# A change to a kernel

A Trainium2 kernel in raw Bass. Each change is traced through the code before it is run; then its result is given, and at the end why.

## The inputs

From the reference program:

~~~python
D_MODEL = 1024
BATCH = 1
SEQ = 512
DEPTH = 2
DEC_BATCH = 8
DEC_SEQ = 8
PAST_LEN = 2048
PAGE_SIZE = 128
N_A = DEPTH // 2
N_B = DEPTH - N_A
CONV_WIDTH = 31
D_FF = 4 * D_MODEL
PLE_DIM = 256
N_HEADS = 8
QK_NOPE = 128
QK_ROPE = 64
V_HEAD = 128
KV_LORA = 512
Q_LORA = 768
ROPE_THETA = 10000.0
Q_BLOCK = 128
EPS = 1e-6
SM_SCALE = (QK_NOPE + QK_ROPE) ** -0.5
kernel_name = 'yoco_conformer_mla_decoder_step'
_drawn_inputs = setup_inputs
def setup_inputs(seed: int = 0) -> dict:
    key = jax.random.key(seed)
    ks = iter(jax.random.split(key, 48))
    def nrm(shape, scale):
        return jax.random.normal(next(ks), shape, jnp.float32) * scale
    def gain(shape):
        return 1.0 + nrm(shape, 0.05)
    n_pages = PAST_LEN // PAGE_SIZE
    n_used = DEC_BATCH * n_pages
    n_phys = n_used + n_used // 4
    page_table = jax.random.permutation(next(ks), n_phys)[:n_used].reshape(DEC_BATCH, n_pages).astype(jnp.int32)
    return {
        'x_prompt': nrm((BATCH, SEQ, D_MODEL), 1.0),
        'x_sample': nrm((DEC_BATCH, DEC_SEQ, D_MODEL), 1.0),
        'state_conv': nrm((N_A, DEC_BATCH, CONV_WIDTH - 1, D_MODEL), 1.0),
        'cache_kv_latent': nrm((n_phys, PAGE_SIZE, KV_LORA), 1.0),
        'cache_k_rope': nrm((n_phys, PAGE_SIZE, QK_ROPE), 1.0),
        'page_table': page_table,
        'p_prompt': nrm((DEPTH, BATCH, SEQ, PLE_DIM), 1.0),
        'p_sample': nrm((DEPTH, DEC_BATCH, DEC_SEQ, PLE_DIM), 1.0),
        'norm_mix_pre': gain((DEPTH, D_MODEL)),
        'norm_mix_post': gain((DEPTH, D_MODEL)),
        'norm_ff_pre': gain((DEPTH, D_MODEL)),
        'norm_ff_post': gain((DEPTH, D_MODEL)),
        'conv_pw1': nrm((N_A, D_MODEL, 2 * D_MODEL), D_MODEL ** -0.5),
        'conv_dw': nrm((N_A, CONV_WIDTH, D_MODEL), CONV_WIDTH ** -0.5),
        'conv_dw_bias': nrm((N_A, D_MODEL), 0.01),
        'conv_ln_g': gain((N_A, D_MODEL)),
        'conv_ln_b': nrm((N_A, D_MODEL), 0.01),
        'conv_pw2': nrm((N_A, D_MODEL, D_MODEL), D_MODEL ** -0.5),
        'kv_in_norm': gain((D_MODEL,)),
        'w_dkv': nrm((D_MODEL, KV_LORA + QK_ROPE), D_MODEL ** -0.5),
        'kv_norm': gain((KV_LORA,)),
        'w_uk': nrm((KV_LORA, N_HEADS, QK_NOPE), KV_LORA ** -0.5),
        'w_uv': nrm((KV_LORA, N_HEADS, V_HEAD), KV_LORA ** -0.5),
        'w_dq': nrm((N_B, D_MODEL, Q_LORA), D_MODEL ** -0.5),
        'q_norm': gain((N_B, Q_LORA)),
        'w_uq': nrm((N_B, Q_LORA, N_HEADS * (QK_NOPE + QK_ROPE)), Q_LORA ** -0.5),
        'w_o': nrm((N_B, N_HEADS * V_HEAD, D_MODEL), (N_HEADS * V_HEAD) ** -0.5),
        'w_up': nrm((DEPTH, D_MODEL, D_FF), D_MODEL ** -0.5),
        'w_down': nrm((DEPTH, D_FF, D_MODEL), D_FF ** -0.5),
        'ple_proj': nrm((DEPTH, PLE_DIM, D_MODEL), PLE_DIM ** -0.5),
        'ple_gate': nrm((DEPTH, D_MODEL, D_MODEL), D_MODEL ** -0.5),
    }
def setup_inputs(seed=0):
    import zlib
    import numpy as np
    out = dict(_drawn_inputs(seed))
    spreads = {}
    factors = {'conv_dw_bias': 2.947, 'conv_ln_b': 6.042}
    for name, (base, spread) in spreads.items():
        noise = np.random.default_rng([zlib.crc32(name.encode()), seed]).standard_normal(out[name].shape)
        drawn = base * np.exp(spread * noise) if base else spread * noise
        out[name] = __import__('jax').numpy.asarray(drawn.astype(out[name].dtype))
    for name, factor in factors.items():
        out[name] = (out[name] * factor).astype(out[name].dtype)
    return out
~~~

## The kernel

This version passes the check below. Parts that the changes do not touch are left out, as marked.

~~~python
from contextlib import ExitStack
import numpy as np
import concourse.bass as bass
from concourse import mybir
F32 = mybir.dt.float32
F32R = mybir.dt.float32r
I32 = mybir.dt.int32
ACT = mybir.ActivationFunctionType
ALU = mybir.AluOpType
AX = mybir.AxisListType
P = 128
D = 1024
KT = D // P
TP, TS = 512, 64
T = TP + TS
# ... lines 16 to 22 stand in the diff
NCH = FF // P // FC
PLE = 256
NH, DN, DR, DV = 8, 128, 64, 128
CL, QL = 512, 768
PAGES, PAGE = 16, 128
# ... lines 28 to 31 left out
SLOT = 4 * (CL + DR)
# ... lines 33 to 41 left out
PHASES = [("pw1", 8, KT, 2, 2), ("pw2", 4, KT, 2, 1), ("mlp0", 4 * NCH, 0, 0, 1), ("ple0", 1, 2, 8, 1),
          ("gate0", 4, KT, 2, 1), ("dkv", 3, KT, 2, (1, 1, 2)), ("dq", 3, KT, 2, 1),
          ("uq", 6, QL // P, 2, (2, 2, 2, 2, 4, 4)), ("kvh", 4, CL // P, 0, 2), ("cache", 32, 0, 0, 8), ("uv", 2, CL // P, 0, 1), ("wo", 4, KT, 2, 1),
          ("mlp1", 4 * NCH, 0, 0, 1), ("ple1", 1, 2, 8, 1), ("gate1", 4, KT, 2, 1)]
RAW0, DENSE0, UNIT0, UNITS = {}, {}, {}, {}
PARTS, KIND = [], []
_d = _u = 0
for _n, _s, _k, _t, _parts in PHASES:
    RAW0[_n], DENSE0[_n], UNIT0[_n] = len(PARTS), _d, _u
# ... lines 51 to 56 left out
STATS = [("x0", KT), ("lm", KT), ("lv", KT), ("y0", KT), ("x1", KT), ("m0", KT), ("x2", KT), ("ck", CL // P),
         ("cq", QL // P), ("y1", KT), ("x3", KT), ("m1", KT)]
NT = dict(STATS)
PAIRS = [(h, 2 * j + t) for j in range(4) for h in range(2) for t in range(2)]
def tiles_of(s):
    if s in ("y0", "y1", "ck", "cq"):
        return PAIRS[:2 * NT[s]]
    if s in ("x1", "x3"):
        return [(h, m) for m in range(KT) for h in range(2)]
    return [(h, m) for h in range(2) for m in range(NT[s])]
SUMS = [("x0", 0), ("x0", 1), ("lm", 0), ("lm", 1), ("lv", 0), ("lv", 1), ("y0", 0), ("y0", 1), ("x1", 0), ("x1", 1),
        ("m0", 0), ("m0", 1), ("x2", 0), ("x2", 1), ("ck", 0), ("ck", 1), ("cq", 0), ("cq", 1),
        ("y1", 0), ("y1", 1), ("x3", 0), ("x3", 1), ("m1", 0), ("m1", 1)]
# ... lines 70 to 96 left out
UP = 8
CHUNK = 24
def unit_of(st, h, m):
    u0 = UNIT0[EVACUATED[st]]
    if st in ("m0", "m1"):
        return u0 + CHUNK * (NCH - 1) + UP + 8 * (m // 4) + 4 * h + m % 4
    return u0 + 4 * (m // 2) + 2 * h + m % 2
def freed(u):
    return BANKS + u + 1
def decoder_step(nc, io):
    with ExitStack() as ctx:
# ... lines 108 to 111 left out
        bank = [ctx.enter_context(nc.psum_tensor(f"bank{i}", [P, 512], F32)) for i in range(8)]
# ... lines 113 to 115 left out
        Y = sb("Y", [P, KT, T])
# ... lines 117 to 119 left out
        acc, sq = sb("acc", [P, 2, H]), sb("sq", [P, 2, H])
        scaled, prod = sb("scaled", [P, 2, H]), sb("prod", [P, 2, H])
        root = sb("root", [P, 2, H])
# ... lines 123 to 127 left out
        S = sb("S", [P, 8064])
# ... lines 129 to 137 left out
        QR = S[:, 0:2304].rearrange("p (j t) -> p j t", j=4)
# ... lines 139 to 150 left out
        ukT = acc[:, :, :].rearrange("p a b -> p (a b)")[:, 0:TP]
        PB = [prod[:, :, :].rearrange("p a b -> p (a b)")[:, 0:TP],
              scaled[:, :, :].rearrange("p a b -> p (a b)")[:, 0:TP]]
        flat = {n: t[:, :, :].rearrange("p a b -> p (a b)") for n, t in
# ... lines 155 to 159 left out
        unit_done, bank_free = sem("unit_done"), sem("bank_free")
# ... lines 161 to 170 left out
        def half(t, m, h):
            return t[:, m, h * H:(h + 1) * H]
# ... lines 173 to 181 left out
        sw_sig, sw_lin, sw_val = sem("sw_sig"), sem("sw_lin"), sem("sw_val")
# ... lines 183 to 186 left out
        rope_in, rot_done, rope_step = sem("rope_in"), sem("rot_done"), sem("rope_step")
        kv_turned, kv_staged, kv_out, cs_done = sem("kv_turned"), sem("kv_staged"), sem("kv_out"), sem("cs_done")
# ... lines 189 to 201 left out
        SLABS = {n: s for n, s, *_ in PHASES}
# ... lines 203 to 215 left out
        v_mm, v_used, uk_mm, uk_used, ql_mm, ql_used = (sem("v_mm"), sem("v_used"), sem("uk_mm"), sem("uk_used"),
                                                        sem("ql_mm"), sem("ql_used"))
# ... lines 218 to 227 left out
        dve_step, dup_set, seen, qsr_zero = sem("dve_step"), sem("dup_set"), sem("seen"), sem("qsr_zero")
        qrs_mm, qrs_c, uv_mm, y_turned, y_copied_v, y_copied_a = (sem("qrs_mm"), sem("qrs_c"), sem("uv_mm"),
# ... lines 230 to 232 left out
        def cache_loads(sp):
            g0 = RAW0["cache"]
            with sp.Fori(0, NS) as i:
# ... lines 236 to 238 left out
                for j in range(RING):
# ... lines 240 to 243 left out
                    if j == 0:
                        sp.wait_ge(lo_done, DENSE0["kvh"] + 4)
# ... lines 246 to 255 left out
        def _(sp):
# ... lines 257 to 263 left out
            def free(g, i=0):
# ... lines 265 to 270 left out
                sp.wait_ge(lo_done, DENSE0[kind] + j + 1)
# ... lines 272 to 307 left out
            sp.dma_start(x_stage[0:TS], io["x_sample"].rearrange("s t c -> (s t) c")).then_inc(x_in, 16)
# ... lines 309 to 329 left out
            for j in range(3):
# ... lines 331 to 336 left out
                else:
                    for c in range(2):
                        sp.dma_start(slot(g, 0, KT * P).rearrange("p (k n) -> p k n", k=KT)[:, :, 64 * c:64 * c + 64],
                                     wk[:, :, CL:CL + DR]).then_inc(landed[g % RING], 16)
# ... lines 341 to 343 left out
            uq = io["w_uq"][0].rearrange("(k p) (h e) -> p k h e", p=P, h=NH)
# ... lines 345 to 369 left out
            dense("wo", io["w_o"][0], KT, 256)
            sp.wait_ge(a_lo, A("o", 1, NH - 1))
# ... lines 372 to 375 left out
        STAGES, GATHER = ("sq", "acc"), ("R2", "root")
        scratch = flat["acc"]
        NK, NKR = scratch[:, 0:32].rearrange("p (c t) -> p c t", c=4), scratch[0:DR, 32:40]
        SN, PN = scratch[0:64, 64:72], scratch[0:64, 72:80]
        TOP, NM, ALPHA, PSUMS, SUMQ = (scratch[0:64, 80 + 8 * k:88 + 8 * k] for k in range(5))
        QS = flat["prod"][:, 0:256].rearrange("p (c q) -> p c q", c=4)
        QSR = flat["prod"][:, 256:384].rearrange("p (r q) -> p r q", r=2)
# ... lines 383 to 389 stand in the diff
        floats = {"ple0": 2048, "ple1": 2048, "uq": 1536}
        def slab_size(d):
            g, k, j = dense_slabs[d]
            return 1024 if (k, j) == ("dkv", 2) else floats.get(k, 2048)
# ... lines 394 to 401 left out
        def used_at(d):
# ... lines 403 to 411 left out
            return unit_done, UNIT0[kind] + UNITS[kind] // SLABS[kind] * (j + 1)
        @block.scalar
        def _(act):
            def hi(d, i=None, per=16):
                s, v = landed_at(d)
                act.wait_ge(s, v if i is None else v + per * i)
                if d >= WRING:
                    s, v = used_at(d - WRING)
                    act.wait_ge(s, v if i is None else v + (16 if KIND[dense_slabs[d][0]][0] == "pw1" or d == 8
                                                            else CHUNK) * i)
                elif i is not None:
                    act.wait_ge(bank_free, BANKS + 16 * i)
                nc.scalar.activation(WH[:, d % WRING, 0:slab_size(d)], raw_of(d), ACT.Copy).then_inc(hi_done, 1)
            def square(st, h, m, src):
                before = prev(SQ, (st, h, m), 2)
                if before:
                    act.wait_ge(acc_done, ACC(*before))
                nc.scalar.activation(sq[:, SQ(st, h, m) % 2, :], src, ACT.Square).then_inc(sq_done, 1)
            def root_of(st, h):
                if st in SCALED_BY_INPUT:
                    act.wait_ge(row_step, ROW(st, h))
                    src = root[:, h, :]
# ... lines 434 to 444 left out
            def split(v, h, m, src):
                if v in read_before:
                    act.wait_ge(unit_done, unit_end(read_before[v], h))
                if v in ("g0", "g1"):
                    act.wait_ge(unit_done, UNIT0["mlp" + v[1]] + CHUNK * NCH)
                g = gain_of[v]
                if g:
                    nc.scalar.activation(half(AH, m, h), src, ACT.Copy, scale=gain(g, m)).then_inc(a_hi, 1)
                else:
                    nc.scalar.activation(half(AH, m, h), src, ACT.Copy).then_inc(a_hi, 1)
# ... lines 455 to 462 left out
            for name, n in GAINS:
                act.dma_start(flat["prod"][row:row + n, 0:P], vec[name].rearrange("(r c) -> r c", c=P)).then_inc(vecs, 16)
# ... lines 465 to 469 left out
            def turned_input(e):
                act.wait_ge(turned, e + 1)
                src = bank[4 + e % 4]
                if e < 17:
                    nc.scalar.activation(X[:, e // 2, TP:T], src[:, 0:TS], ACT.Copy).then_inc(unturned_a, 1)
# ... lines 475 to 500 left out
            def gates(m):
                for h in range(2):
                    act.wait_ge(bank_free, freed(4 * m + 2 * h + 1))
                    nc.scalar.activation(prod[:, h, :], prod[:, h, :], ACT.Sigmoid).then_inc(gate_sig, 1)
            def products(m):
                act.wait_ge(v_done, 3 * m + 6)
                for n in range(CWP):
                    c, k = CWV + n, (CWP - 1) * m + n - 1
                    dst = flat[STAGES[k % 2]] if n else flat[GATHER[m % 2]]
# ... lines 510 to 515 left out
                    nc.scalar.activation(dst[:, TP:T].rearrange("p (s t) -> p s t", s=NS),
# ... lines 517 to 541 left out
            hi(2)
            for m in range(KT):
                if m < KT - 1:
                    gates(m + 1)
                    hi(m + 3)
# ... lines 547 to 552 left out
            give_state(KT - 1)
            for h in range(2):
                for m in range(KT):
                    act.wait_ge(centred, KT * h + m + 1)
# ... lines 557 to 579 stand in the diff
                    for m in range(KT):
                        act.wait_ge(x_done, XU(st, h, m))
                        split(v, h, m, half(X, m, h))
            def mlp(layer):
                phase, v = f"mlp{layer}", f"g{layer}"
                d0, u0, stx = DENSE0[phase], UNIT0[phase], f"x{2 * layer + 1}"
                b0 = UP * NCH * layer
                with act.Fori(0, NCH) as i:
                    for j in range(4):
                        hi(d0 + j + 1, i)
                        if j == 3:
                            for h in range(2):
                                act.wait_ge(acc_done, SQ(stx, h, 0) - 2 + 2 * i)
                                act.wait_ge(ones_set, 3)
                                nc.scalar.activation(sq[:, SQ(stx, h, 0) % 2, :],
# ... lines 595 to 598 left out
                        for k in range(5):
# ... lines 600 to 604 left out
                            if k:
                                n, q = n - 1, k - 1
                                act.wait_ge(bank_free, freed(u0 + n) + CHUNK * i)
                                nc.scalar.activation(half(BH, 2 * j + q % 2, q // 2), prod[:, n % 2, :], ACT.Copy)\
# ... lines 609 to 611 left out
                for e in range(4):
                    kt, part = e // 2, e % 2
                    a, b = (0, TP) if part == 0 else (TP, T)
# ... lines 615 to 617 left out
                for h in range(2):
                    for m in range(KT):
                        act.wait_ge(bank_free, freed(unit_of(st, h, m)))
                        square(st, h, m, half(Y, m, h))
                    root_of(st, h)
                for h in range(2):
                    for m in range(KT):
                        act.wait_ge(x_done, XU(st, h, m))
                        split(v, h, m, half(X, m, h))
                hi(DENSE0[f"ple{layer}"] + 1)
                d0, u0 = DENSE0[f"gate{layer}"], UNIT0[f"gate{layer}"]
                for j in range(4):
                    if d0 + j + 1 < len(dense_slabs):
                        hi(d0 + j + 1)
                    for k in range(4):
                        n = 4 * j + k
                        act.wait_ge(unit_done, u0 + n + 1)
                        if n >= 2:
# ... lines 636 to 643 stand in the diff
                    act.wait_ge(xg_done, XG(0, h, m))
                    split("kv", h, m, half(X, m, h))
                    square("x2", h, m, half(X, m, h))
            hi_steps("dkv")
            for h in range(2):
                root_of("x2", h)
            for h in range(2):
                for m in range(KT):
                    split("mx", h, m, half(X, m, h))
            hi(DENSE0["dq"] + 1)
            for h, m in tiles_of("ck"):
                act.wait_ge(bank_free, freed(unit_of("ck", h, m)))
                square("ck", h, m, half(CK, m, h))
            hi(DENSE0["dq"] + 2)
# ... lines 658 to 663 left out
            hi(DENSE0["dq"] + 3)
            for h, m in tiles_of("cq"):
                act.wait_ge(bank_free, freed(unit_of("cq", h, m)))
                square("cq", h, m, half(Y, m, h))
            for h in range(2):
                root_of("cq", h)
            for h in range(2):
                for m in range(6):
                    act.wait_ge(sc_done, SC("cq", h, m))
                    split("cq", h, m, scaled[:, SC("cq", h, m) % 2, :])
            for j in range(6):
                hi(DENSE0["uq"] + j + 1)
# ... lines 676 to 681 left out
                nc.scalar.activation(kv_stage[0:n, 0:CL], bank[4][0:n, 0:CL], ACT.Copy).then_inc(kv_staged, 1)
                nc.scalar.activation(kv_stage[0:n, CL:CL + DR], bank[5][0:n, 0:DR], ACT.Copy).then_inc(kv_staged, 1)
                act.wait_ge(kv_staged, 2 * j + 2)
                for a, b, prompt, sample in ((0, CL, "new_kv_prompt", "new_kv_sample"),
                                             (CL, CL + DR, "new_kr_prompt", "new_kr_sample")):
# ... lines 687 to 733 left out
            pt(NH - 1, 3)
            head_out(NH - 1)
            def key(c, n):
# ... lines 737 to 739 left out
                dst, src = (BH[:, c, 0:TP], bank[4 + c][:, 0:TP]) if c < 4 else (BH[:, :, TP:T], rope_bank)
                nc.scalar.activation(dst, src, ACT.Copy).then_inc(key_hi, 1)
            def queries(i):
                act.wait_ge(new_in, 5 + 5 * i)
                act.wait_ge(score_mm, 1 + 4 * i)
                nc.scalar.activation(AH[:, 0:4, TP:T], QS, ACT.Copy).then_inc(q_hi, 1)
                nc.scalar.activation(AH[:, 4:6, TP:T], QSR, ACT.Copy).then_inc(q_hi, 1)
            def new_values(i):
                act.wait_ge(new_nat, 2 + i)
                nc.scalar.activation(NEWC, bank[4][0:TQ, 0:CL], ACT.Copy).then_inc(new_nat_c, 1)
# ... lines 750 to 782 left out
            hi(DENSE0["uv"])
            nc.scalar.activation(BH[:, :, 0:TP], QLAT[:, :, :], ACT.Copy).then_inc(b_hi, 1)
            for hd in range(NH):
                if hd % 4 == 0:
# ... lines 787 to 794 stand in the diff
                if b >= 2:
                    act.wait_ge(y_out[b % 2], 16 * (b // 2))
                nc.scalar.activation(yflat[0:n, (b % 2) * D:(b % 2) * D + 512], bank[4 + 2 * (b % 2)][0:n, 0:512],
                                     ACT.Copy).then_inc(y_copied_a, 1)
# ... lines 799 to 808 left out
        def _(pool):
            def lo(d, i=None):
                pool.wait_ge(hi_done, d + 1 + (0 if i is None else RING * i))
                n = slab_size(d)
                nc.gpsimd.tensor_tensor(WL[:, d % WRING, 0:n], raw_of(d), WH[:, d % WRING, 0:n].bitcast(F32),
                                        ALU.subtract).then_inc(lo_done, 1)
            def add(st, h, m):
                pool.wait_ge(sq_done, SQ(st, h, m))
                src = sq[:, SQ(st, h, m) % 2, :]
                if m == 0:
                    before = [k for k in SUMS[:SUMS.index((st, h))] if k[1] == h]
                    if before:
                        pool.wait_ge(rstd_done, RSTD(*before[-1]))
                    nc.gpsimd.tensor_copy(acc[:, h, :], src).then_inc(acc_done, 1)
                else:
                    pool.wait_ge(acc_done, ACC(st, h, m - 1))
                    nc.gpsimd.tensor_tensor(acc[:, h, :], acc[:, h, :], src, ALU.add).then_inc(acc_done, 1)
# ... lines 826 to 836 left out
            for s, n in ((bank_free, BANKS), (v_done, 3), (u_lo, 2), (key_lo, 5), (score_mm, 1), (new_nat, 1),
                         (lat_out, 1)):
                pool.sem_inc(s, n)
            lo(0)
            for h in range(2):
                for m in range(KT):
                    add("x0", h, m)
            lo(1)
            def gated_rows(m):
                pool.wait_ge(gate_sig, 2 * m + 1)
                nc.gpsimd.tensor_tensor(V[:, m, CW - 1:CW - 1 + H], scaled[:, 0, :], prod[:, 0, :], ALU.mult)\
                    .then_inc(v_done, 1)
                pool.wait_ge(gate_sig, 2 * m + 2)
                nc.gpsimd.tensor_tensor(V[:, m, CW - 1 + H:VP], scaled[:, 1, 0:TP - H], prod[:, 1, 0:TP - H],
                                        ALU.mult).then_inc(v_done, 1)
                nc.gpsimd.tensor_tensor(
                    V[:, m, VP:VW].rearrange("p (s c) -> p s c", s=NS)[:, :, CW - 1:VSQ],
                    scaled[:, 1, TP - H:H].rearrange("p (s c) -> p s c", s=NS),
                    prod[:, 1, TP - H:H].rearrange("p (s c) -> p s c", s=NS), ALU.mult).then_inc(v_done, 1)
            gated_rows(0)
            lo(2)
            for m in range(KT):
                if m < KT - 1:
                    gated_rows(m + 1)
                    lo(m + 3)
                z = flat[GATHER[m % 2]]
                for n in range(1, CWP):
                    k = (CWP - 1) * m + n - 1
                    pool.wait_ge(prod_done, 2 * (CWP * m + n + 1))
                    if n > 1:
                        pool.wait_ge(z_step, k)
                    nc.gpsimd.tensor_tensor(z, z, flat[STAGES[k % 2]], ALU.add).then_inc(z_step, 1)
# ... lines 869 to 880 stand in the diff
                for h in range(2):
                    pool.wait_ge(sc_done, SC(st, h, KT - 1))
                    nc.gpsimd.memset(Y[:, :, h * H:(h + 1) * H], 0.0).then_inc(y_zero, 1)
                    nc.gpsimd.memset(acc[:, h, :], 0.0).then_inc(acc_zero, 1)
            def mlp(layer):
                phase = f"mlp{layer}"
                d0, b0, stx = DENSE0[phase], UP * NCH * layer, f"x{2 * layer + 1}"
                pool.wait_ge(acc_zero, 2 * layer + 2)
                with pool.Fori(0, NCH) as i:
                    for j in range(4):
                        lo(d0 + j + 1, i)
                        if j == 3:
                            for h in range(2):
                                pool.wait_ge(sq_done, SQ(stx, h, 0) + 2 * i)
                                pool.wait_ge(acc_done, SQ(stx, h, 0) - 2 + 2 * i)
                                nc.gpsimd.tensor_tensor(acc[:, h, :], acc[:, h, :], sq[:, SQ(stx, h, 0) % 2, :], ALU.add)\
                                    .then_inc(acc_done, 1)
                        if j < 2:
                            for k in range(4):
                                n, h, m = 4 * j + k, k // 2, 2 * j + k % 2
                                pool.wait_ge(u_hi, b0 + n + 1 + UP * i)
                                nc.gpsimd.tensor_tensor(half(BL, m, h), prod[:, n % 2, :], half(BH, m, h).bitcast(F32),
                                                        ALU.subtract).then_inc(u_lo, 1)
                st = f"m{layer}"
                for h in range(2):
                    for m in range(KT):
                        add(st, h, m)
                for h in range(2):
                    for m in range(KT):
                        scale(st, h, m, half(Y, m, h))
                lo(DENSE0[f"ple{layer}"] + 1)
# ... lines 912 to 919 stand in the diff
                    add("x2", h, m)
            lo_steps("dkv")
            lo(DENSE0["dq"] + 1)
            for h, m in tiles_of("ck"):
                add("ck", h, m)
            lo(DENSE0["dq"] + 2)
# ... lines 926 to 928 left out
            lo(DENSE0["dq"] + 3)
            for h, m in tiles_of("cq"):
                add("cq", h, m)
            for h in range(2):
                for m in range(6):
                    scale("cq", h, m, half(Y, m, h))
            pool.wait_ge(ck_val, 8)
            nc.gpsimd.tensor_copy(CS[:, :, :], CK[:, :, TP:T]).then_inc(cs_done, 1)
# ... lines 937 to 944 stand in the diff
            steps = [0]
            def link(ins):
                steps[0] += 1
                ins.then_inc(dve_step, 1)
                dve.wait_ge(dve_step, steps[0])
            def lo(v, h, m, src):
                dve.wait_ge(a_hi, A(v, h, m))
                g = gain_of[v]
                if g:
                    nc.vector.scalar_tensor_tensor(out=half(AL, m, h), in0=src, scalar=gain(g, m),
                                                   in1=half(AH, m, h).bitcast(F32), op0=ALU.mult, op1=ALU.subtract)\
                        .then_inc(a_lo, 1)
                else:
                    nc.vector.tensor_tensor(half(AL, m, h), src, half(AH, m, h).bitcast(F32), ALU.subtract)\
                        .then_inc(a_lo, 1)
            def row(st, h):
# ... lines 961 to 966 left out
                nc.vector.tensor_tensor(root[:, h, :], bank[4 + h][:, 0:H], R2[:, h, :], ALU.mult).then_inc(row_step, 1)
            def rstd(st, h):
                dve.wait_ge(root_done, ROOT(st, h))
                if st in SCALED_BY_INPUT:
                    link(nc.vector.reciprocal(root[:, h, :], root[:, h, :]))
                    f = acc[:, h, :] if st in ("m0", "m1") else R1[:, h, :]
                    nc.vector.tensor_tensor(R2[:, h, :], root[:, h, :], f, ALU.mult).then_inc(rstd_done, 1)
                else:
                    r = R1 if st[0] == "x" else R2
                    nc.vector.reciprocal(r[:, h, :], root[:, h, :]).then_inc(rstd_done, 1)
            def update(st, h, post, v):
                for m in range(KT + 1):
                    if m < KT:
                        dve.wait_ge(sc_done, SC(st, h, m))
                        nc.vector.scalar_tensor_tensor(out=half(X, m, h), in0=scaled[:, SC(st, h, m) % 2, :],
                                                       scalar=gain(post, m), in1=half(X, m, h), op0=ALU.mult,
                                                       op1=ALU.add).then_inc(x_done, 1)
                    if m:
                        lo(v, h, m - 1, half(X, m - 1, h))
            def evacuate(phase, dst, units, done=0):
                for n, (h, m) in list(enumerate(units))[done:]:
                    u = UNIT0[phase] + n
                    dve.wait_ge(unit_done, u + 1)
                    nc.vector.tensor_copy(dst(h, m), bank[u % BANKS][:, 0:H]).then_inc(bank_free, 1)
            pairs = PAIRS
# ... lines 992 to 1001 left out
            def scaled_rows(m, h):
                for t, buf in enumerate((scaled, prod)):
# ... lines 1004 to 1007 left out
                    nc.vector.tensor_tensor(buf[:, h, :], bank[n][:, 0:H], R1[:, h, :], ALU.mult).then_inc(bank_free, 1)
            def convolve(m, parity):
                vm, ym = V[:, bass.ds(m, 1), :], Y[:, bass.ds(m, 1), :]
# ... lines 1011 to 1013 left out
                for c in range(CWV):
                    for part in range(2):
                        if part == 0:
                            dst, src = ym[:, 0, 0:TP], vm[:, 0, c:c + TP]
                        else:
                            dst = ym[:, 0, TP:T].rearrange("p (s t) -> p s t", s=NS)
                            src = vm[:, 0, VP:VW].rearrange("p (s c) -> p s c", s=NS)[:, :, c:c + TQ]
                        w = wm[:, 0, c:c + 1]
                        if c == 0:
                            nc.vector.tensor_scalar(dst, src, w, gm, ALU.mult, ALU.add).then_inc(conv_step, 1)
                        else:
                            dve.wait_ge(conv_step, 2 * c + part - 1 + 2 * CWV * m)
                            nc.vector.scalar_tensor_tensor(out=dst, in0=src, scalar=w, in1=dst, op0=ALU.mult,
                                                           op1=ALU.add).then_inc(conv_step, 1)
                dve.wait_ge(z_step, CWP - 1 + (CWP - 1) * m)
                dve.wait_ge(conv_step, 2 * CWV + 2 * CWV * m)
                nc.vector.tensor_tensor(ym[:, 0, :], ym[:, 0, :], flat[GATHER[parity]], ALU.add).then_inc(tile_done, 1)
# ... lines 1031 to 1033 left out
            for m in range(KT):
                lo("x0", 0, m, half(X, m, 0))
            dve.wait_ge(unturned_a, 8)
            for m in range(KT):
                lo("x0", 1, m, half(X, m, 1))
# ... lines 1039 to 1057 left out
                nc.vector.tensor_scalar(R2[:, h, :], bank[4 + h][:, 0:H], 1.0 / D, None, ALU.mult).then_inc(rstd_done, 1)
            for h in range(2):
                dve.wait_ge(rstd_done, RSTD("lm", h))
                for m in range(KT):
                    nc.vector.tensor_tensor(half(Y, m, h), half(Y, m, h), R2[:, h, :], ALU.subtract).then_inc(centred, 1)
            dve.wait_ge(centred, 16)
            for h in range(2):
                rstd("lv", h)
                for m in range(KT + 1):
                    if m < KT:
                        n, k = KT * h + m, SC("sw", h, m) % 2
                        dve.wait_ge(sw_sig, n + 1)
                        nc.vector.tensor_scalar(scaled[:, k, :], scaled[:, k, :], gain("ln_g", m), gain("ln_b", m),
                                                ALU.mult, ALU.add).then_inc(sw_lin, 1)
                        dve.wait_ge(sw_lin, n + 1)
                        nc.vector.tensor_tensor(prod[:, n % 2, :], prod[:, n % 2, :], scaled[:, k, :], ALU.mult)\
                            .then_inc(sw_val, 1)
                    if m:
                        lo("sw", h, m - 1, prod[:, (n if m == KT else n - 1) % 2, :])
            def after_mixer(phase, st, post, v, stx):
                evacuate(phase, lambda h, m: half(Y, m, h), pairs)
                for h in range(2):
                    rstd(st, h)
                    update(st, h, post, v)
            def mlp(layer):
                phase, v = f"mlp{layer}", f"g{layer}"
                u0, b0 = UNIT0[phase], UP * NCH * layer
                dve.wait_ge(y_zero, 2 * layer + 2)
                with dve.Fori(0, NCH) as i:
                    for n in range(UP):
                        dve.wait_ge(relu_done, b0 + n + 1 + UP * i)
                        dve.wait_ge(u_lo, b0 + n + 1 + UP * i)
                        nc.vector.tensor_tensor(prod[:, n % 2, :], scaled[:, n % 2, :], bank[(u0 + n) % BANKS][:, 0:H],
                                                ALU.mult).then_inc(bank_free, 1)
                    for n in range(UP, CHUNK):
# ... lines 1093 to 1095 left out
                        nc.vector.tensor_tensor(half(Y, m, h), half(Y, m, h), bank[(u0 + n) % BANKS][:, 0:H], ALU.add)\
                            .then_inc(bank_free, 1)
                for h in range(2):
                    rstd(f"x{2 * layer + 1}", h)
                for e in range(4):
                    kt, part = e // 2, e % 2
                    a, b = (0, TP) if part == 0 else (TP, T)
# ... lines 1103 to 1111 left out
                for h in range(2):
                    update(st, h, f"ff_post{layer}", v)
                    for m in range(KT):
                        u = up + 8 * h + m
                        dve.wait_ge(unit_done, u + 1)
                        nc.vector.tensor_copy(half(Y, m, h), bank[u % BANKS][:, 0:H]).then_inc(bank_free, 1)
                ug = UNIT0[f"gate{layer}"]
                for n, (h, m) in enumerate(GATE_ORDER):
                    u = ug + n
                    dve.wait_ge(sig_done, 16 * layer + n + 1)
                    nc.vector.tensor_tensor(scaled[:, n % 2, :], prod[:, n % 2, :], half(Y, m, h), ALU.mult)\
                        .then_inc(bank_free, 1)
                    dve.wait_ge(bank_free, freed(u))
# ... lines 1125 to 1137 left out
            dve.wait_ge(bank_free, freed(UNIT0["dkv"] + 9))
            link(nc.vector.tensor_tensor(KR, KR, r1, ALU.mult))
            for h in range(2):
                for m in range(KT):
                    lo("mx", h, m, half(X, m, h))
            evacuate("dq", lambda h, m: half(Y, m, h), pairs[:4])
# ... lines 1144 to 1147 left out
            evacuate("dq", lambda h, m: half(Y, m, h), pairs[:8], 4)
# ... lines 1149 to 1158 left out
            evacuate("dq", lambda h, m: half(Y, m, h), pairs[:12], 8)
# ... lines 1160 to 1163 left out
            for h in range(2):
                for m in range(6):
                    lo("cq", h, m, scaled[:, SC("cq", h, m) % 2, :])
            def rotate(n, t):
                dve.wait_ge(rot_done, n + 1)
                for b, c0, c1 in ((6, 0, TP), (7, TP, T)):
                    nc.vector.tensor_tensor(flat["prod"][:, c0:c1], bank[b][:, 0:c1 - c0], SIN[:, c0:c1], ALU.mult)\
                        .then_inc(rope_step, 1)
                nc.vector.tensor_tensor(t, t, COS, ALU.mult).then_inc(rope_step, 1)
                dve.wait_ge(rope_step, 4 * n + 3)
                nc.vector.tensor_tensor(t, t, flat["prod"][:, 0:T], ALU.add).then_inc(rope_step, 1)
                dve.wait_ge(rope_step, 4 * n + 4)
            dve.wait_ge(rope_in, 16)
            rotate(0, KR)
            for n, (h, m) in enumerate(pairs + pairs[:8]):
                u = UNIT0["uq"] + n
                dve.wait_ge(unit_done, u + 1)
                dst = half(Y, m, h) if n < 16 else half(QR, m, h)
                nc.vector.tensor_copy(dst, bank[u % BANKS][:, 0:H]).then_inc(bank_free, 1)
            dve.wait_ge(bank_free, freed(UNIT0["uq"] + 23))
            for j in range(4):
                rotate(1 + j, QR[:, j, :])
# ... lines 1186 to 1191 stand in the diff
            dve.wait_ge(consts, 48)
            dve.wait_ge(kv_out, 32 * 5)
            def head_values(hd):
                dve.wait_ge(v_mm, hd // 2 + 1)
                if hd:
                    dve.wait_ge(pv_mm, hd)
                for q in range(2):
                    nc.vector.tensor_copy(vn[:, 256 * q:256 * q + 256].rearrange("p (k v) -> p k v", k=2),
                                          bank[1 + q][:, 0:512].rearrange("p (k e v) -> p k e v", k=2, e=2)[:, :, hd % 2])\
# ... lines 1201 to 1208 stand in the diff
                nc.vector.tensor_copy(QLAT.rearrange("p c (s h t) -> p c s h t", s=NS, h=NH)[:, :, :, hd, :],
                                      bank[3][:, 0:256].rearrange("p (c s t) -> p c s t", c=4, s=NS))\
                    .then_inc(ql_used, 1)
            def top(hd, qb):
# ... lines 1213 to 1215 left out
                nc.vector.tensor_tensor(b[:, qb * P:(qb + 1) * P], b[:, qb * P:(qb + 1) * P], cmask, ALU.add)\
# ... lines 1217 to 1227 left out
                w = (qb + 1) * P
                nc.vector.tensor_scalar(PB[n % 2][:, 0:w], PB[n % 2][:, 0:w], tiny[:, c + 3:c + 4], None,
                                        ALU.mult).then_inc(p_ready, 1)
            def head_out(hd):
# ... lines 1232 to 1238 stand in the diff
                head_values(hd)
                top(hd, 1)
                norm(hd, 0)
                norm(hd, 1)
                top(hd, 2)
                if hd < NH - 1:
                    head_uk(hd + 1)
# ... lines 1246 to 1249 left out
                if hd < NH - 1:
                    head_latent(hd + 1)
                norm(hd, 3)
            head_out(NH - 1)
            dve.wait_ge(cs_done, 1)
            dve.wait_ge(ql_used, NH)
# ... lines 1256 to 1263 left out
            def queries(i):
                dve.wait_ge(q_hi, 2 + 2 * i)
                nc.vector.tensor_tensor(AL[:, 0:4, TP:T], QS, AH[:, 0:4, TP:T].bitcast(F32), ALU.subtract)\
                    .then_inc(q_lo, 1)
                nc.vector.tensor_tensor(AL[:, 4:6, TP:T], QSR, AH[:, 4:6, TP:T].bitcast(F32), ALU.subtract)\
                    .then_inc(q_lo, 1)
            def key(c, n):
                dve.wait_ge(key_hi, c + 1 + 5 * n)
                dst, part, src = (BL[:, c, 0:TP], BH[:, c, 0:TP], bank[4 + c][:, 0:TP]) if c < 4 else \
                    (BL[:, :, TP:T], BH[:, :, TP:T], rope_bank)
# ... lines 1274 to 1276 left out
            def new_top(i):
                dve.wait_ge(new_mm, 1 + i)
                step(nc.vector.tensor_tensor(SN, bank[3][0:64, 256:264], nmask, ALU.add))
# ... lines 1280 to 1308 left out
            def gain_output(j, i):
# ... lines 1310 to 1312 left out
                else:
                    dve.wait_ge(out_done, j + OUTS * i)
                    nc.vector.scalar_tensor_tensor(out=OUT, in0=OUT, scalar=col(ALPHA, j), in1=bank[2][0:64, :],
                                                   op0=ALU.mult, op1=ALU.add).then_inc(out_done, 1)
# ... lines 1317 to 1360 left out
        def _(pe):
# ... lines 1362 to 1371 left out
            def unit(u, d, kt, n, c, h, src, ready=None, i=None, per_iter=0, last_of_slab=False):
                b = bank[u % BANKS][:, 0:H]
                pe.wait_ge(bank_free, u + 1 if i is None else u + 1 + per_iter * i)
# ... lines 1375 to 1391 left out
            def product(phase, kt, n, tiles, v, src=None, after=()):
                u = UNIT0[phase]
                for j in range(SLABS[phase]):
# ... lines 1395 to 1398 left out
                    for h in range(2):
                        for t in range(nt):
# ... lines 1401 to 1404 left out
                            pe.wait_ge(bank_free, u + 1)
# ... lines 1406 to 1427 left out
                    ins = nc.tensor.transpose(dst[:, 0:NG], flat["prod"][0:NG, 0:P], ident[0:NG, 0:NG])
# ... lines 1429 to 1446 left out
            def pw1_units(m, parity, h):
                pe.wait_ge(lo_done, 1 + m)
                for t in range(2):
                    u = 2 * h + t
                    pe.wait_ge(bank_free, u + 1 + 4 * m)
# ... lines 1452 to 1505 left out
            def mlp(layer):
                phase = f"mlp{layer}"
                d0, u0, b0 = DENSE0[phase], UNIT0[phase], UP * NCH * layer
                with pe.Fori(0, NCH) as i:
                    n = 0
                    for j in range(4):
                        slab_ready(d0 + j, i)
                        for h in range(2):
                            for t in range(2 if j < 2 else 4):
                                pe.wait_ge(bank_free, u0 + n + 1 + CHUNK * i)
# ... lines 1516 to 1532 left out
                for e in range(4):
# ... lines 1534 to 1540 left out
                    else:
                        ins = nc.tensor.transpose(bank[7][:, 0:TS], p_stage[0:TS, 4, kt * P:(kt + 1) * P],
                                                  ident[0:TS, 0:TS])
# ... lines 1544 to 1556 left out
            def rot(n, t):
                if n:
                    pe.wait_ge(rope_step, 4 * n)
                nc.tensor.matmul(bank[6][:, 0:TP], ROT, t[:, 0:TP], start=True, stop=True)
                nc.tensor.matmul(bank[7][:, 0:TS], ROT, t[:, TP:T], start=True, stop=True).then_inc(rot_done, 1)
            pe.wait_ge(rope_in, 16)
            pe.wait_ge(dve_step, KR_STEP)
            rot(0, KR)
            u = UNIT0["uq"]
            for j in range(6):
                d = DENSE0["uq"] + j
                slab_ready(d)
                for h in range(2):
                    for t in range(2):
                        pe.wait_ge(bank_free, u + 1)
# ... lines 1572 to 1578 left out
                if j < 5:
                    t0, n = tokens[j]
                    pe.wait_ge(rope_step, 4)
                    pe.wait_ge(rstd_done, RSTD("cq", 1))
                    if j:
                        pe.wait_ge(kv_staged, 2 * j)
                    for c in range(4):
                        nc.tensor.transpose(bank[4][0:n, c * P:(c + 1) * P], CK[:, c, t0:t0 + n], ident[:, :])
# ... lines 1587 to 1603 stand in the diff
                w = head_slab(hd)[0]
                slab_ready(DENSE0["kvh"] + hd // 2)
                if hd:
                    pe.wait_ge(kvt_used, hd)
# ... lines 1608 to 1612 left out
            def pair_values(hd, q):
                w = head_slab(hd)[0]
                if hd and q == 0:
                    pe.wait_ge(v_used, 2 * hd)
                for kb in (2 * q, 2 * q + 1):
                    for k in range(4):
                        a = 1024 + k * 256
                        ins = three(bank[1 + q][:, (kb % 2) * 256:(kb % 2) * 256 + 256],
                                    (BH[:, k, kb * P:(kb + 1) * P], BL[:, k, kb * P:(kb + 1) * P]),
                                    (WH[:, w, a:a + 256], WL[:, w, a:a + 256]), k == 0, k == 3, None)
                if q == 1:
                    ins.then_inc(v_mm, 1)
            def head_uk(hd):
                raw = head_slab(hd)[1]
                if hd:
                    pe.wait_ge(ql_used, hd)
                for k in range(4):
                    a = k * 256 + hd % 2 * P
                    ins = nc.tensor.transpose(bank[3][:, k * P:(k + 1) * P], raw[:, a:a + P], ident[:, :])
                ins.then_inc(uk_mm, 1)
            def head_latent(hd):
                pe.wait_ge(uk_used, hd + 1)
                if hd % 2:
                    pe.sem_inc(pe_read_raw, 1)
                for c in range(4):
                    ins = nc.tensor.matmul(bank[3][:, c * TS:(c + 1) * TS], ukT[:, c * P:(c + 1) * P], Y[:, hd, TP:T],
                                           start=True, stop=True)
                ins.then_inc(ql_mm, 1)
            def head_scores(hd, qb):
# ... lines 1642 to 1649 left out
                nc.tensor.matmul(dst, Y[:, hd, q], kT[:, 0:w], start=True, stop=False)
                nc.tensor.matmul(dst, QR[r0:r0 + DR, hd // 2, q], KR[r0:r0 + DR, 0:w], start=False, stop=True)\
# ... lines 1652 to 1661 left out
            def head_out(hd):
                pe.wait_ge(pt_used, 4 * hd + 4)
                pe.wait_ge(v_used, 2 * hd + 2)
                if hd:
                    pe.wait_ge(a_lo, A("o", 0, hd - 1))
                for k in range(4):
# ... lines 1668 to 1678 stand in the diff
                if hd:
                    head_turn(hd - 1, 3)
                head_scores(hd, 1)
                if hd:
# ... lines 1683 to 1687 left out
                if more:
                    head_uk(hd + 1)
                head_turn(hd, 1)
                if pair:
                    pair_values(hd + 1, 0)
# ... lines 1693 to 1695 left out
                if pair:
                    pair_values(hd + 1, 1)
                head_turn(hd, 2)
            head_turn(NH - 1, 3)
            head_out(NH - 1)
            pe.wait_ge(a_lo, A("o", 0, NH - 1))
            pe.wait_ge(ql_used, NH)
            g0 = RAW0["cache"]
            def page_slab(j, c):
                src = RAW[:, (g0 + j) % RING]
                if c < 4:
                    for q in range(4):
                        ins = nc.tensor.transpose(bank[4 + c][:, q * P:(q + 1) * P],
                                                  src[:, q * CL + c * P:q * CL + (c + 1) * P], ident[:, :])
                else:
                    for q in range(2):
                        a = 4 * CL + q * P
# ... lines 1713 to 1812 left out
            pe.wait_ge(a_lo, A("o", 1, NH - 1))
# ... lines 1814 to 1833 left out
def shape_constants():
# ... lines 1835 to 1839 left out
    hd = DR // 2
# ... lines 1841 to 1843 left out
    c[:, 320:320 + T] = np.tile(np.cos(ang), (P // hd, 1))
    c[:, 896:896 + T] = np.tile(np.sin(ang), (P // hd, 1))
# ... lines 1846 to 1866 left out
~~~

## The check

Each version is built for the chip and then run in the instruction-level simulator with its race detector on. The run must end, and the outputs must be finite and agree with the reference within bounds. A version can fail by a data race, a semaphore race, a deadlock, NaN or inf, wrong values, a read of memory that it has not written, or a refusal by the build. The simulator fills memory that was never written with NaN and refuses most reads of bytes that still belong to an earlier tile.

## Change 1, to the kernel above

~~~diff
--- before.py
+++ after.py
@@ -16,7 +16,7 @@
 H = T // 2
 NS, TQ = 8, 8
 CW = 31
-CWV = 21
+CWV = 20
 CWP = CW - CWV
 FF = 4 * D
 FC = 4
@@ -383,7 +383,7 @@
         NEWC, NPT = flat["sq"][0:TQ, 0:CL], flat["root"][0:TQ, 0:64]
         SP = flat["scaled"][0:64, 0:512]
         rope_bank = bank[3][:, 0:256].rearrange("p (a b) -> p a b", a=4)
-        DUP = flat["sq"][:, 0:256].rearrange("p (e c) -> p e c", e=2)
+        DUP = flat["root"][:, 0:256].rearrange("p (e c) -> p e c", e=2)
         def col(t, j):
             return t[:, j:j + 1]
         dense_slabs = [(g, k, j) for g, (k, j) in enumerate(KIND) if k != "cache"]
@@ -557,23 +557,29 @@
                     square("lv", h, m, half(Y, m, h))
             for h in range(2):
                 root_of("lv", h)
-            for h in range(2):
-                for m in range(KT):
-                    n = KT * h + m
+            for n in range(2 * KT + 1):
+                if n < 2 * KT:
+                    h, m = divmod(n, KT)
                     act.wait_ge(sc_done, SC("sw", h, m))
                     if n >= 2:
                         act.wait_ge(a_lo, A("x0", 1, KT - 1) + n - 1)
                     nc.scalar.activation(prod[:, n % 2, :], scaled[:, SC("sw", h, m) % 2, :], ACT.Sigmoid,
                                          bias=gain("ln_b", m), scale=gain("ln_g", m)).then_inc(sw_sig, 1)
-                    act.wait_ge(sw_val, n + 1)
-                    split("sw", h, m, prod[:, n % 2, :])
-            def hi_steps(phase, done=0):
-                for j in range(done, SLABS[phase]):
+                if n:
+                    h, m = divmod(n - 1, KT)
+                    act.wait_ge(sw_val, n)
+                    split("sw", h, m, prod[:, (n - 1) % 2, :])
+            def hi_steps(phase):
+                for j in range(SLABS[phase]):
                     hi(DENSE0[phase] + j + 1)
-            def after_mixer(st, v):
-                for h, m in PAIRS:
-                    act.wait_ge(bank_free, freed(unit_of(st, h, m)))
-                    square(st, h, m, half(Y, m, h))
+            def after_mixer(phase, st, v, done=0):
+                for j in range(5):
+                    if done <= j < 4:
+                        hi(DENSE0[phase] + j + 1)
+                    if j:
+                        for h, m in PAIRS[4 * j - 4:4 * j]:
+                            act.wait_ge(bank_free, freed(unit_of(st, h, m)))
+                            square(st, h, m, half(Y, m, h))
                 for h in range(2):
                     root_of(st, h)
                 for h in range(2):
@@ -636,8 +642,7 @@
                             act.wait_ge(bank_free, freed(u0 + n - 2))
                         nc.scalar.activation(prod[:, n % 2, :], bank[(u0 + n) % BANKS][:, 0:H], ACT.Sigmoid)\
                             .then_inc(sig_done, 1)
-            hi_steps("pw2", 1)
-            after_mixer("y0", "ff0")
+            after_mixer("pw2", "y0", "ff0", 1)
             mlp(0)
             for h in range(2):
                 for m in range(KT):
@@ -787,8 +792,7 @@
                     hi(DENSE0["uv"] + hd // 4 + 1)
                 act.wait_ge(uv_mm, hd + 1)
                 nc.scalar.activation(AH[:, hd, TP:T], bank[hd % 4][:, 0:TS], ACT.Copy).then_inc(a_hi, 1)
-            hi_steps("wo")
-            after_mixer("y1", "ff1")
+            after_mixer("wo", "y1", "ff1")
             mlp(1)
             for b, (t0, n) in enumerate(tokens):
                 act.wait_ge(y_turned, 2 * b + 1)
@@ -869,12 +873,16 @@
             for h in range(2):
                 for m in range(KT):
                     scale("sw", h, m, half(Y, m, h))
-            def lo_steps(phase, done=0):
-                for j in range(done, SLABS[phase]):
+            def lo_steps(phase):
+                for j in range(SLABS[phase]):
                     lo(DENSE0[phase] + j + 1)
-            def after_mixer(st, stx):
-                for h, m in PAIRS:
-                    add(st, h, m)
+            def after_mixer(phase, st, done=0):
+                for j in range(5):
+                    if done <= j < 4:
+                        lo(DENSE0[phase] + j + 1)
+                    if j:
+                        for h, m in PAIRS[4 * j - 4:4 * j]:
+                            add(st, h, m)
                 for h in range(2):
                     for m in range(KT):
                         scale(st, h, m, half(Y, m, h))
@@ -912,8 +920,7 @@
                 for j in range(4):
                     if DENSE0[f"gate{layer}"] + j + 1 < len(dense_slabs):
                         lo(DENSE0[f"gate{layer}"] + j + 1)
-            lo_steps("pw2", 1)
-            after_mixer("y0", "x1")
+            after_mixer("pw2", "y0", 1)
             mlp(0)
             for h in range(2):
                 for m in range(KT):
@@ -937,8 +944,7 @@
             lo_steps("uq")
             lo_steps("kvh")
             lo_steps("uv")
-            lo_steps("wo")
-            after_mixer("y1", "x3")
+            after_mixer("wo", "y1")
             mlp(1)
         @block.vector
         def _(dve):
@@ -1186,6 +1192,8 @@
             for e in range(2):
                 for r in range(2):
                     nc.vector.tensor_copy(DUP[:, e, DR * r:DR * r + DR], ident[:, DR * e:DR * e + DR]).then_inc(dup_set, 1)
+            dve.wait_ge(uk_mm, 1)
+            nc.vector.tensor_copy(ukT, bank[3][:, 0:CL]).then_inc(uk_used, 1)
             dve.wait_ge(qrs_mm, 1)
             nc.vector.tensor_copy(QRS.rearrange("p (s h t) -> p h s t", s=NS, h=NH),
                                   bank[5][:, 0:512].rearrange("p (h s t) -> p h s t", s=NS, h=NH)).then_inc(qrs_c, 1)
@@ -1201,8 +1209,7 @@
                         .then_inc(v_used, 1)
             def head_uk(hd):
                 dve.wait_ge(uk_mm, hd + 1)
-                if hd:
-                    dve.wait_ge(ql_mm, hd)
+                dve.wait_ge(ql_mm, hd)
                 nc.vector.tensor_copy(ukT, bank[3][:, 0:CL]).then_inc(uk_used, 1)
             def head_latent(hd):
                 dve.wait_ge(ql_mm, hd + 1)
@@ -1232,7 +1239,6 @@
                 dve.wait_ge(a_hi, A("o", 0, hd))
                 nc.vector.tensor_tensor(AL[:, hd, 0:TP], bank[7][:, 0:TP], AH[:, hd, 0:TP].bitcast(F32), ALU.subtract)\
                     .then_inc(a_lo, 1)
-            head_uk(0)
             head_latent(0)
             for hd in range(NH):
                 top(hd, 0)
@@ -1587,17 +1593,6 @@
                     nc.tensor.transpose(bank[5][0:n, 0:DR], KR[0:DR, t0:t0 + n], ident[0:DR, 0:DR])\
                         .then_inc(kv_turned, 1)
             pe.wait_ge(bank_free, freed(u - 1))
-            for j in range(4):
-                rot(1 + j, QR[:, j, :])
-            pe.wait_ge(rope_step, 20)
-            pe.wait_ge(kv_staged, 10)
-            pe.wait_ge(dup_set, 4)
-            for h in range(NH):
-                e = h % 2
-                ins = nc.tensor.matmul(bank[5][:, h * TS:(h + 1) * TS], DUP[:, e, :],
-                                       QR[:, h // 2, TP:T], start=True, stop=True)
-            ins.then_inc(qrs_mm, 1)
-            pe.wait_ge(qrs_c, 1)
             def head_slab(hd):
                 return (DENSE0["kvh"] + hd // 2) % WRING, RAW[:, (RAW0["kvh"] + hd // 2) % RING]
             def head_keys(hd):
@@ -1668,11 +1663,24 @@
                     ins = nc.tensor.matmul(bank[7][:, k * P:TP], vn[:, k * P:(k + 1) * P], PT[:, k, k * P:TP],
                                            start=k == 0, stop=k == 3)
                 ins.then_inc(pv_mm, 1)
+            rot(1, QR[:, 0, :])
             head_keys(0)
+            rot(2, QR[:, 1, :])
             head_uk(0)
-            for q in range(2):
-                pair_values(0, q)
+            pair_values(0, 0)
+            rot(3, QR[:, 2, :])
+            pair_values(0, 1)
+            rot(4, QR[:, 3, :])
+            pe.wait_ge(rope_step, 20)
+            pe.wait_ge(kv_staged, 10)
+            pe.wait_ge(dup_set, 4)
+            for h in range(NH):
+                e = h % 2
+                ins = nc.tensor.matmul(bank[5][:, h * TS:(h + 1) * TS], DUP[:, e, :],
+                                       QR[:, h // 2, TP:T], start=True, stop=True)
+            ins.then_inc(qrs_mm, 1)
             head_latent(0)
+            pe.wait_ge(qrs_c, 1)
             for hd in range(NH):
                 more, pair = hd < NH - 1, hd % 2 == 1 and hd < NH - 1
                 head_scores(hd, 0)
~~~

### Trace

1. The hunks in order.
 - `CWV` 21 to 20, so `CWP` goes from 10 to 11: the tap split between VectorE and ScalarE/GpSimd.
 - `DUP` moves from `flat["sq"]` to `flat["root"]`, floats 0 to 255.
 - ScalarE swish loop: skewed by one, with sigmoid n issued before split n-1.
 - ScalarE and GpSimd `after_mixer`: `hi`/`lo` slab steps interleaved with squares/adds, four PAIRS at a time; `hi_steps`/`lo_steps` lose `done`.
 - VectorE: the first `ukT` copy moves ahead of the `qrs_mm` wait; `head_uk(0)` is removed.
 - TensorE: rotations are interleaved with `head_keys(0)`, `head_uk(0)` and `pair_values(0, q)`; the qrs matmuls follow; the `qrs_c` wait comes after `head_latent(0)`.

2. `CWV`. VectorE waits use `2 * c + part - 1 + 2 * CWV * m` and `z_step` at `CWP - 1 + (CWP - 1) * m`. With `CWP - 1` = 10, GpSimd runs n = 1..10, k = 10m + n - 1, and posts 10 increments per m, so VectorE waits for 10, 20, ..., 80. `prod_done` is waited at `2 * (CWP * m + n + 1)`: m = 0, n = 1 gives 4; m = 7, n = 10 gives 176, which is 8 * 11 * 2. ScalarE takes `c = CWV + n` for n = 0..10, taps 20 to 30, while VectorE takes 0 to 19. All 31 taps are covered once.

3. Does any parity depend on `CWP`? `STAGES[k % 2]` has k = 10m + n - 1. The first k of m is 10m, even; formerly it was 9m, whose parity alternated. GpSimd uses `flat[STAGES[k % 2]]` with the same k as ScalarE, and both loops over m are Python loops. `GATHER[m % 2]` does not change. The reuse waits in ScalarE's `products` are left out; the expressions printed beside them use `CWP` symbolically. GpSimd waits for `z_step` k only when n > 1; for n = 1 it touches the other z, so no chain is needed. VectorE's loop has `convolve(m, parity)` with `bass.ds(m, 1)`, multiplied through `2 * CWV * m`, independent of the odd or even count. Consistent where printed.

4. The swish skew. ScalarE n = 0: waits `sc_done` for SW 0, writes `prod[0]`, `sw_sig` 1. n = 1: waits `sc_done` for SW 1, writes `prod[1]`, then waits `sw_val` 1 and splits `prod[0]`. n = 2: waits `a_lo` at base + 1 and overwrites `prod[0]`. Must split 0 on ScalarE and lo 0 on VectorE be finished? lo 0 waits `a_hi` of split 0 and reads `prod[0]`, then posts `a_lo`; the wait for base + n - 1 = base + 1 therefore covers both.

5. Does that wait deadlock with VectorE? VectorE at m = 0 waits `sw_sig` 1 and posts `sw_val` 1, then at m = 1 waits `sw_sig` 2, computes, and does lo 0. ScalarE has issued sigmoid 1 before split 0, so `sw_sig` 2 arrives. At n = 2 ScalarE needs lo 0, which follows VectorE's m = 1 and split 0, both available. At the h boundary VectorE runs m = 8: lo for m = 7, which is n = 7, before starting n = 8. ScalarE n = 8 waits `a_lo` base + 7, which is lo 0..6, done after m = 7. ScalarE then splits 7, VectorE does lo 7 and then `rstd("lv", 1)`; its `root_of` was issued before this loop. At n = 8 ScalarE waits `sc_done` of SW(h=1, 0), from GpSimd `scale`, which needs `rstd_done` for lv, h = 1, from VectorE.

6. So the question is whether ScalarE n = 8 stands ahead of something VectorE needs for `rstd("lv", 1)`. The skewed loop issues, in iteration n = 8: wait `sc_done` SC("sw",1,0), sigmoid 8, then split 7. VectorE, in h = 0, at m = KT runs `lo("sw", 0, 7, ...)`, which begins with `dve.wait_ge(a_hi, A(v, h, m))`, the increment of split 7. Only after that does VectorE enter h = 1 and execute `rstd("lv", 1)`, which posts `rstd_done`.

7. What does GpSimd `scale("sw", 1, 0, ...)` need? Its body is left out. It multiplies `half(Y, m, h)` by a per-token row into `scaled` and posts `sc_done`. The row for "lv" is produced by `nc.vector.reciprocal(r[:, h, :], root[:, h, :]).then_inc(rstd_done, 1)`, where "lv" starts with "l", so r is R2 and half 1 is written only in `rstd("lv", 1)`. Before then `R2[:, 1, :]` holds the "lm" mean. A correct passing `scale` must wait for that reciprocal: any version without it would race with VectorE's write, and this version's parent passes the race detector. The old order split n = 7 before waiting for SC at n = 8, so the parent had no cycle.

8. The cycle by numbers: ScalarE at n = 8 waits `sc_done` for SW 8; GpSimd waits for `rstd_done` RSTD("lv", 1); VectorE waits `a_hi` for split 7; split 7 sits behind ScalarE's n = 8 wait on its in-order queue. Could another instruction give split 7? It is issued only by `if n:` at n = 8, after the sigmoid. Could VectorE's reciprocal for h = 1 be issued earlier? `rstd("lv", h)` is the first line of each h iteration, so no. Values are exact thresholds; no later increments can fill them. The four instructions wait on one another on every schedule.

9. `after_mixer`. ScalarE j = 0: `hi` of slab 0 or nothing with `done` = 1; j = 1: `hi` slab 1, then squares for PAIRS 0..3, evacuated by VectorE after units 0..3. GpSimd has the matching order. `PAIRS[12:16]` is taken at j = 4. `hi(d)` with d+1 needs slab d - 1 or so used, which depends on TensorE units whose banks VectorE frees without ScalarE; TensorE runs on. For "pw2" the argument `1` keeps slab 0 skipped, as `hi_steps("pw2", 1)` did. Nothing here closes a cycle by the printed lines.

10. `DUP` in `root`: `root` last holds the "cq" values, which VectorE's `rstd` reads earlier; `PN`-style users and `NPT` in `root` come in the cache phase. Other uses of `root` between are in left-out lines, as are those of `sq`.

11. Head order: VectorE rotates 1..4, copies DUP, then waits `uk_mm` 1. TensorE issues `rot(1)`, which waits `rope_step` 4; `head_keys(0)`; `rot(2)` waits 8, and so on. VectorE needs only `rot_done`, so the chain advances. `uk_mm` 1 comes before `rot(3)`; `ukT` in `acc` is then written, `uk_used` 1. The qrs matmuls post `qrs_mm`, then `head_latent(0)` waits `uk_used` 1, available. `head_uk(1)` waits `uk_mm` 2 and `ql_mm` 1. Whether `head_keys(0)` writes bank 6 or 7 is left out; this would be a later matter.

12. Weighing: the convolution counts agree and the attention reorder hangs together where printed. The swish skew closes a four-way wait at the change of half, n = 8, early in the program and on every schedule. The only unseen link is `scale`'s wait for the lv row, which is forced by the R2 write. The forecast is a deadlock there.

Verdict before the run: it deadlocks (chance of passing: 6 in 100).

### Result

The version deadlocked.

~~~text
DeadlockException: Deadlock detected!
simulate(): machine quiescent with 52 timeline(s) still parked — deadlock:
  core 0 I-1222: parked on SemWait { wait: SyncWait { sync_type: semaphore, id: 125, ant_name: Some("sc_done"), wait_mode: sem_ge_imm, wait_value: Some(9), wait_reg: None }, receive_overhead_ns: 4 }
  core 0 I-126: parked on SemWait { wait: SyncWait { sync_type: semaphore, id: 105, ant_name: Some("lo_done"), wait_mode: sem_ge_reg, wait_value: None, wait_reg: Some("SP_tmp_123") }, receive_overhead_ns: 0 }
  core 0 I-3269: parked on SemWait { wait: SyncWait { sync_type: semaphore, id: 120, ant_name: Some("rstd_done"), wait_mode: sem_ge_imm, wait_value: Some(6), wait_reg: None }, receive_overhead_ns: 8 }
  core 0 I-5484: parked on SemWait { wait: SyncWait { sync_type: semaphore, id: 122, ant_name: Some("a_hi"), wait_mode: sem_ge_imm, wait_value: Some(24), wait_reg: None }, receive_overhead_ns: 7 }
[cut]
~~~

## Trying a fix

Steps 6 to 8 name the cycle. `sc_done` 9 is the wait before sigmoid 8, `a_hi` 24 is split 7 (16 for x0 plus 8), and `rstd_done` 6 is lv's second half; the message is cut. The repair must issue split 7 before that `sc_done` wait, while keeping the skew.

~~~diff
--- before.py
+++ after.py
@@ -558,16 +558,16 @@
             for h in range(2):
                 root_of("lv", h)
-            for n in range(2 * KT + 1):
-                if n < 2 * KT:
-                    h, m = divmod(n, KT)
-                    act.wait_ge(sc_done, SC("sw", h, m))
-                    if n >= 2:
-                        act.wait_ge(a_lo, A("x0", 1, KT - 1) + n - 1)
-                    nc.scalar.activation(prod[:, n % 2, :], scaled[:, SC("sw", h, m) % 2, :], ACT.Sigmoid,
-                                         bias=gain("ln_b", m), scale=gain("ln_g", m)).then_inc(sw_sig, 1)
-                if n:
-                    h, m = divmod(n - 1, KT)
-                    act.wait_ge(sw_val, n)
-                    split("sw", h, m, prod[:, (n - 1) % 2, :])
+            for h in range(2):
+                for m in range(KT + 1):
+                    n = KT * h + m
+                    if m < KT:
+                        act.wait_ge(sc_done, SC("sw", h, m))
+                        if n >= 2:
+                            act.wait_ge(a_lo, A("x0", 1, KT - 1) + n - 1)
+                        nc.scalar.activation(prod[:, n % 2, :], scaled[:, SC("sw", h, m) % 2, :], ACT.Sigmoid,
+                                             bias=gain("ln_b", m), scale=gain("ln_g", m)).then_inc(sw_sig, 1)
+                    if m:
+                        act.wait_ge(sw_val, n)
+                        split("sw", h, m - 1, prod[:, (n - 1) % 2, :])
             def hi_steps(phase):
                 for j in range(SLABS[phase]):
~~~

At m = KT of the first half only split 7 is issued, so VectorE can finish lo 7 and post `rstd_done` 6 before sigmoid 8 is due. Each half still keeps one sigmoid ahead, and every count stays: 16 `sw_sig`, 16 splits, with `a_lo` guarding each `prod` buffer. The remaining risk is a hidden fault later, in the new place of `DUP` or in `head_keys(0)` running earlier, whose buffers are in left-out lines. Chance of passing: 73 in 100.

The patched version passed the check.

The run confirms that the ring is gone and no second fault shows; the patched version was not run on a chip. The patch cures it, giving up the issue of sigmoid 8 ahead of split 7. "The repair must issue split 7 before that `sc_done` wait" is too strong: VectorE could instead run `rstd("lv", 1)` before half 0's last `lo`. The forecast's risk rested on left-out lines.

## Why change 1 failed

An in-order queue closes a ring when a wait stands ahead of the instruction whose increment another engine needs before it can satisfy that wait. This comes from the code and the message. The parent kept the same VectorE order but issued split 7 first, which protected it. The Trainium skill's page on debugging hangs names unsatisfiable semaphore waits as a cause, so a chip would hang too; not run.

The trace in hindsight. Steps 6 to 8 decided it, and the message bears them out. The four of step 8 and the "four-way wait" of step 12 count split 7, which is queued behind ScalarE's wait; the ring has three semaphore waits. Step 10 is wrong to put `PN` in `root`: `SN, PN` are slices of `scratch`, which is `flat["acc"]`, and of the names it gives as cache-phase users only `NPT` lies in `root`. Step 9 numbers the slabs one too low: the call at j = 0 is `hi(DENSE0[phase] + j + 1)`, which takes slab 1 of the phase, and it is this call, not slab 0, that `done` = 1 skips. The verdict rests on neither. Step 7 argued the left-out body of `scale` from the write of R2, and the parked `rstd_done` wait supports it. Steps 3, 10 and 11 also leaned on left-out lines. The patched version's pass settles for the simulator, taken together, the doubts about the tap split, `DUP` in `root`, the interleaved `after_mixer` and the head order.

To carry over. When a loop is skewed so that step n's wait comes before step n-1's output, check at each trip, and above all where an outer index changes, that what the new wait needs does not itself depend on the delayed output, whether directly or through the waits of other engines.
